# PEER stage: a twelfth gather-ring slot, a smaller dense-expert share (24 to 16 key rows) with its weight table moved, and a new order of dense and transpose work around each weigh step on TensorE

A Trainium2 kernel in raw Bass, reviewed for correctness before it was run.

## The reference

~~~python
import math
import jax, jax.numpy as jnp
from jax import lax
import numpy as np
D_MODEL = 2048
BATCH = 1
SEQ = 256
DEPTH = 1
DEC_BATCH = 8
DEC_SEQ = 1
PAST_LEN = 2048
PAGE_SIZE = 128
GLA_HEADS = 4
GLA_DK = (D_MODEL // 2) // GLA_HEADS
GLA_DV = D_MODEL // GLA_HEADS
GLA_RANK = 16
GLA_TAU = 16
GLA_CHUNK = 64
CONV_DIM = D_MODEL
CONV_WIDTH = 3
PEER_HEADS = 8
N_KEYS = 128
N_EXPERTS = N_KEYS * N_KEYS
PEER_TOPK = 16
DQ_HALF = 128
PEER_BLOCK = 128
EPS = 1e-6
W_IN_WIDTHS = (GLA_HEADS * GLA_DK, GLA_HEADS * GLA_DK, GLA_HEADS * GLA_DV, GLA_HEADS * GLA_DV,
               GLA_RANK, CONV_DIM, CONV_DIM, CONV_DIM, D_MODEL, D_MODEL)
D_IN = sum(W_IN_WIDTHS)
kernel_name = "gla_shortconv_peer_hybrid_step"
def rmsnorm(x, g):
    xf = x.astype(jnp.float32)
    xf = xf * lax.rsqrt(jnp.mean(xf * xf, axis=-1, keepdims=True) + EPS)
    return (xf * g.astype(jnp.float32)).astype(x.dtype)
def gla_chunked(q, k, v, loga, s0):
    B, L, H, DK = q.shape
    DV = v.shape[-1]
    C = math.gcd(L, GLA_CHUNK)
    n = L // C
    def to_chunks(t):
        return t.astype(jnp.float32).reshape(B, n, C, H, t.shape[-1]).transpose(1, 0, 3, 2, 4)
    qs, ks, vs, gs = to_chunks(q), to_chunks(k), to_chunks(v), to_chunks(loga)
    causal = jnp.tril(jnp.ones((C, C), dtype=bool))
    def step(S, inp):
        qc, kc, vc, gc = inp
        b = jnp.cumsum(gc, axis=2)
        diff = b[:, :, :, None, :] - b[:, :, None, :, :]
        decay = jnp.exp(jnp.where(causal[None, None, :, :, None], diff, -jnp.inf))
        attn = jnp.einsum('bhid,bhjd,bhijd->bhij', qc, kc, decay)
        o = (jnp.einsum('bhij,bhjv->bhiv', attn, vc)
             + jnp.einsum('bhid,bhdv->bhiv', qc * jnp.exp(b), S))
        bl = b[:, :, -1:, :]
        S_new = (jnp.exp(bl[:, :, 0, :])[..., None] * S
                 + jnp.einsum('bhjd,bhjv->bhdv', kc * jnp.exp(bl - b), vc))
        return S_new, o
    S_fin, o = lax.scan(step, s0.astype(jnp.float32), (qs, ks, vs, gs))
    o = o.transpose(1, 0, 3, 2, 4).reshape(B, L, H, DV)
    return o.astype(q.dtype), S_fin.astype(s0.dtype)
def peer(h, w_query, sub_keys, expert_u, expert_v):
    B, L, D = h.shape
    T = B * L
    ht = h.reshape(T, D)
    q = (ht @ w_query).reshape(T, PEER_HEADS, 2, DQ_HALF)
    s1 = jnp.einsum('thd,nd->thn', q[:, :, 0], sub_keys[0]).astype(jnp.float32)
    s2 = jnp.einsum('thd,nd->thn', q[:, :, 1], sub_keys[1]).astype(jnp.float32)
    v1, i1 = lax.top_k(s1, PEER_TOPK)
    v2, i2 = lax.top_k(s2, PEER_TOPK)
    cand = (v1[..., :, None] + v2[..., None, :]).reshape(T, PEER_HEADS, PEER_TOPK * PEER_TOPK)
    cidx = (i1[..., :, None] * N_KEYS + i2[..., None, :]).reshape(T, PEER_HEADS, PEER_TOPK * PEER_TOPK)
    top, pos = lax.top_k(cand, PEER_TOPK)
    idx = jnp.take_along_axis(cidx, pos, axis=-1)
    g = jax.nn.softmax(top, axis=-1).astype(h.dtype)
    blk = math.gcd(T, PEER_BLOCK)
    nb = T // blk
    def one_block(args):
        xb, ib, gb = args
        u = jnp.take(expert_u, ib, axis=0)
        a = jnp.einsum('thkd,td->thk', u, xb)
        w = gb * jax.nn.gelu(a, approximate=False)
        vg = jnp.take(expert_v, ib, axis=0)
        return jnp.einsum('thk,thkd->td', w, vg)
    out = lax.map(one_block, (ht.reshape(nb, blk, D),
                              idx.reshape(nb, blk, PEER_HEADS, PEER_TOPK),
                              g.reshape(nb, blk, PEER_HEADS, PEER_TOPK)))
    return out.reshape(B, L, D)
def layer(x, s_gla, s_conv, norm1_g, w_in, w_alpha_up, b_alpha, gla_norm_g, conv_w, conv_b,
          w_out, norm2_g, w_query, sub_keys, expert_u, expert_v):
    B, L, _ = x.shape
    h = rmsnorm(x, norm1_g)
    p = h @ w_in
    points = []
    acc = 0
    for w in W_IN_WIDTHS[:-1]:
        acc += w
        points.append(acc)
    q, k, v, r, alr, cb, cc, cx, ga, gb = jnp.split(p, points, axis=-1)
    loga = jax.nn.log_sigmoid((alr @ w_alpha_up + b_alpha).astype(jnp.float32)) / GLA_TAU
    q = q.reshape(B, L, GLA_HEADS, GLA_DK) * (GLA_DK ** -0.5)
    k = k.reshape(B, L, GLA_HEADS, GLA_DK)
    v = v.reshape(B, L, GLA_HEADS, GLA_DV)
    loga = loga.reshape(B, L, GLA_HEADS, GLA_DK)
    o, s_gla_new = gla_chunked(q, k, v, loga, s_gla)
    o = rmsnorm(o, gla_norm_g.reshape(GLA_HEADS, GLA_DV))
    y_a = jax.nn.silu(r) * o.reshape(B, L, GLA_HEADS * GLA_DV)
    u = cc * cx
    buf = jnp.concatenate([s_conv.astype(u.dtype), u], axis=1)
    z = conv_b
    for j in range(CONV_WIDTH):
        z = z + buf[:, j:j + L] * conv_w[j]
    y_b = cb * z
    s_conv_new = buf[:, L:]
    m = jax.nn.sigmoid(ga) * y_a + jax.nn.sigmoid(gb) * y_b
    x = x + m @ w_out
    x = x + peer(rmsnorm(x, norm2_g), w_query, sub_keys, expert_u, expert_v)
    return x, s_gla_new, s_conv_new.astype(s_conv.dtype)
def setup_inputs(seed: int = 0) -> dict:
    key = jax.random.key(seed)
    ks = jax.random.split(key, 20)
    nrm = jax.random.normal
    f32 = jnp.float32
    return {
        "x_prompt": nrm(ks[0], (BATCH, SEQ, D_MODEL), f32),
        "x_sample": nrm(ks[1], (DEC_BATCH, DEC_SEQ, D_MODEL), f32),
        "state_gla": 0.5 * nrm(ks[2], (DEPTH, DEC_BATCH, GLA_HEADS, GLA_DK, GLA_DV), f32),
        "state_conv": nrm(ks[3], (DEPTH, DEC_BATCH, CONV_WIDTH - 1, CONV_DIM), f32),
        "norm1_g": 1.0 + 0.02 * nrm(ks[4], (DEPTH, D_MODEL), f32),
        "w_in": nrm(ks[5], (DEPTH, D_MODEL, D_IN), f32) * D_MODEL ** -0.5,
        "w_alpha_up": nrm(ks[6], (DEPTH, GLA_RANK, GLA_HEADS * GLA_DK), f32) * GLA_RANK ** -0.5,
        "b_alpha": 1.0 + 0.1 * nrm(ks[7], (DEPTH, GLA_HEADS * GLA_DK), f32),
        "gla_norm_g": 1.0 + 0.02 * nrm(ks[8], (DEPTH, GLA_HEADS * GLA_DV), f32),
        "conv_w": nrm(ks[9], (DEPTH, CONV_WIDTH, CONV_DIM), f32) * CONV_WIDTH ** -0.5,
        "conv_b": 0.02 * nrm(ks[10], (DEPTH, CONV_DIM), f32),
        "w_out": nrm(ks[11], (DEPTH, D_MODEL, D_MODEL), f32) * D_MODEL ** -0.5,
        "norm2_g": 1.0 + 0.02 * nrm(ks[12], (DEPTH, D_MODEL), f32),
        "w_query": nrm(ks[13], (DEPTH, D_MODEL, PEER_HEADS * 2 * DQ_HALF), f32) * D_MODEL ** -0.5,
        "sub_keys": nrm(ks[14], (DEPTH, 2, N_KEYS, DQ_HALF), f32) * DQ_HALF ** -0.5,
        "expert_u": nrm(ks[15], (DEPTH, N_EXPERTS, D_MODEL), f32) * D_MODEL ** -0.5,
        "expert_v": 0.1 * nrm(ks[16], (DEPTH, N_EXPERTS, D_MODEL), f32),
        "norm_f_g": 1.0 + 0.02 * nrm(ks[17], (D_MODEL,), f32),
    }
def reference(x_prompt, x_sample, state_gla, state_conv, norm1_g, w_in, w_alpha_up, b_alpha,
              gla_norm_g, conv_w, conv_b, w_out, norm2_g, w_query, sub_keys, expert_u, expert_v,
              norm_f_g):
    xp, xs = x_prompt, x_sample
    zero_gla = jnp.zeros((BATCH, GLA_HEADS, GLA_DK, GLA_DV), state_gla.dtype)
    zero_conv = jnp.zeros((BATCH, CONV_WIDTH - 1, CONV_DIM), state_conv.dtype)
    gla_p, conv_p, gla_s, conv_s = [], [], [], []
    for l in range(DEPTH):
        wts = (norm1_g[l], w_in[l], w_alpha_up[l], b_alpha[l], gla_norm_g[l], conv_w[l], conv_b[l],
               w_out[l], norm2_g[l], w_query[l], sub_keys[l], expert_u[l], expert_v[l])
        xp, sg, sc = layer(xp, zero_gla, zero_conv, *wts)
        gla_p.append(sg)
        conv_p.append(sc)
        xs, sg, sc = layer(xs, state_gla[l], state_conv[l], *wts)
        gla_s.append(sg)
        conv_s.append(sc)
    y_prompt = rmsnorm(xp, norm_f_g)
    y_sample = rmsnorm(xs, norm_f_g)
    return (y_prompt, y_sample, jnp.stack(gla_p), jnp.stack(conv_p), jnp.stack(gla_s), jnp.stack(conv_s))
_drawn_inputs = setup_inputs
def setup_inputs(seed=0):
    import zlib
    import numpy as np
    out = dict(_drawn_inputs(seed))
    spreads = {}
    factors = {'gla_norm_g': 8.0, 'conv_b': 5.646, 'norm2_g': 8.0, 'norm_f_g': 2.823}
    for name, (base, spread) in spreads.items():
        noise = np.random.default_rng([zlib.crc32(name.encode()), seed]).standard_normal(out[name].shape)
        drawn = base * np.exp(spread * noise) if base else spread * noise
        out[name] = __import__('jax').numpy.asarray(drawn.astype(out[name].dtype))
    for name, factor in factors.items():
        out[name] = (out[name] * factor).astype(out[name].dtype)
    return out
~~~

## The kernel before

This version passed the check below.

Parts that the change does not touch are left out, as marked.

~~~python
from contextlib import ExitStack
import concourse.bass as bass
from concourse import mybir
F32 = mybir.dt.float32
F32R = mybir.dt.float32r
BF16 = mybir.dt.bfloat16
U32 = mybir.dt.uint32
ALU = mybir.AluOpType
ACT = mybir.ActivationFunctionType
AX_X = mybir.AxisListType.X
P = 128
EPS = 1e-6
CHUNK = 128
TAU = 16.0
ONE = 1
NEG_BIG = -3.0e38
def hybrid_step(nc, x_prompt, x_sample, state_gla, state_conv, norm1_g, w_in, w_alpha_up, b_alpha,
                gla_norm_g, conv_w, conv_b, w_out, norm2_g, w_query, sub_keys, expert_u, expert_v,
                norm_f_g, y_prompt, y_sample, gla_prompt, conv_prompt, gla_sample, conv_sample):
    D = x_prompt.shape[2]
    TP, TS = x_prompt.shape[1], x_sample.shape[0]
    T = TP + TS
    KT = D // P
    H, DK, DV = state_gla.shape[2:]
    KD = DK // P
    HV = DV // P
    RANK = w_alpha_up.shape[1]
    NKEY = sub_keys.shape[2]
    PH, TOPK = 8, 16
    assert T == 2 * P + TS and KD == 2 and HV == 4 and TS * TOPK == P and NKEY == P
    COL_K = H * DK
    COL_V = 2 * H * DK
    COL_R = COL_V + H * DV
    COL_ALR = COL_R + H * DV
    COL_CB = COL_ALR + RANK
    COL_CC, COL_CX, COL_GA, COL_GB = (COL_CB + D * j for j in (1, 2, 3, 4))
    SIX = (COL_R, COL_GA, COL_CB, COL_CC, COL_CX, COL_GB)
    B_Q, B_K, B_V, B_SIX = 1, 1 + H * KD, 1 + 2 * H * KD, 1 + 2 * H * KD + KT
    SIX_PER_HEAD = 2 * 6 * 2
    B_OUT = B_SIX + H * SIX_PER_HEAD
    B_QRY = B_OUT + KT
    B_END = B_QRY + 2 * PH
    N_PAR = 6
    WARM = (16, 16, 4)
    STRIP = 32
    N_CONSTS, N_LATE_CONSTS = 25, 13
    N_LINKS = 18
    POSTS = 2 * 4 * 2
# ... lines 49 to 63 left out
    with ExitStack() as ctx:
# ... lines 65 to 68 left out
        def room(nbytes):
# ... lines 70 to 72 left out
            return at
        def size(shape, nbytes=4):
            n = nbytes
            for s in shape[1:]:
# ... lines 77 to 80 left out
        def sem(name):
            return ctx.enter_context(nc.semaphore(name))
# ... lines 83 to 128 left out
        S = sb("S", [P, KD, DV])
# ... lines 130 to 139 left out
        N_S = 8
# ... lines 141 to 165 left out
        bank = [ctx.enter_context(nc.psum_tensor(f"bank{b}", [P, 512], F32)) for b in range(8)]
        ACC, MISC, OB, KV0, KV1, OS = 0, 2, 3, 4, 5, 6
        N_BLK, N_SUM = 2 * PH, 9
# ... lines 169 to 199 left out
        idx_turned = sb("idx_turned", [P, 3, TOPK], U32)
        rstd_hj = sb("rstd_hj", [P, 2])
        pick_j = sb("pick_j", [P, PH, TS])
        picks = sb("picks", [P, 2, TOPK])
        wide = sb("wide", [P, 2, PH, TOPK])
        own = sb("own", [P, 2, PH, TOPK])
        own_s = sb("own_s", [P, 2, PH])
        idx_all = sb("idx_all", [P, N_BLK * TOPK], U32)
        g_all = sb("g_all", [P, N_BLK * TOPK])
        w_all = sb("w_all", [P, N_BLK * TOPK])
        idx_s = sb("idx_s", [P, PH], U32)
        g_s = sb("g_s", [P, PH])
        w_s = sb("w_s", [P, PH])
        x2_junk = sb_at("x2_junk", [P, 512], F32, where[0])
        weigher = [sb(f"weigher{s}", [P, TOPK, STRIP]) for s in range(2)]
        own32 = sb_at("own32", [P, 4, STRIP], F32, at_xsT)
        widened = [sb_at(f"widened{s}", [P, TS, TOPK], F32, at_act + (4 + 0) * size([P, D]) + s * size([P, P])) for s in range(2)]
        diag_s = [sb(f"diag_s{s}", [P, TS]) for s in range(PH)]
        RING = 11
        ring_at = ([at_act + 3 * size([P, D])] + [at_w + s * size([P, D]) for s in (2, 3)]
                   + [at_tok + s * size([P, D]) for s in range(3)] + [at_w + s * size([P, D]) for s in (0, 1)]
                   + [at_raw, at_qk + 2 * size([P, D]), at_sc + size([P, D])])
        ring = [sb_at(f"ring{s}", [P, D], F32, at) for s, at in enumerate(ring_at)]
        at_g_row = where[0]
        g_row = sb("g_row", [P, D])
        two = 2 * size([P, D])
        wq_at = (at_qk + size([P, D]), at_raw + two, at_raw, at_w, at_qk + size([P, D]), at_raw + two, at_raw,
                 at_qk + size([P, D]))
        wq = [sb_at(f"wq{h}", [P, KT, 2 * P], F32, wq_at[h]) for h in range(PH)]
        xs_rep = sb_at("xs_rep", [P, D], F32, at_g_row)
        gf_c = sb_at("gf_c", [P, 512], F32, at_head)
        y_junk = sb_at("y_junk", [P, 512], F32, at_sc)
        mod32 = sb_at("mod32", [P, STRIP], F32, at_spread + size([P, P]))
        same32 = sb_at("same32", [P, 4, STRIP], F32, at_spread)
        y_out_at = x2_tok
        N_SHARED = 24
        FIRST_SHARED = NKEY - N_SHARED
        LAST_PICKED = FIRST_SHARED * NKEY - 1
        N_DN, PART, GROUP = 4, 8, 16
        N_QUARTER, N_GRP, N_STEP = 4 * N_SHARED, 2 * P // GROUP, 2 * N_SHARED
        w_tab = sb_at("w_tab", [P, N_SHARED, 2 * P], F32, at_raw + size([P, D]))
        at_tab_end = at_raw + size([P, D]) + size([P, N_SHARED, 2 * P])
        rst_row = sb_at("rst_row", [P, 2 * P], F32, at_tab_end - size([P, 2 * P]))
        xn_s = sb_at("xn_s", [P, D], F32, at_tab_end - size([P, 2 * P]) - size([P, D]))
        rst_diag = sb_at("rst_diag", [P, 2, P], F32, at_raw + size([P, D]))
        all_ones = sb_at("all_ones", [P, P], F32, at_raw + size([P, D]) + size([P, 2 * P]))
        dn = [sb_at(f"dn{s}", [P, D], F32, at) for s, at in
              enumerate((at_w, at_w + size([P, D]), at_h2T, at_h2T + size([P, D])))]
        uT = [sb_at(f"uT{s}", [P, 4, P], F32, at_act + s * size([P, 4, P])) for s in range(4)]
        y0_sb = sb_at("y0_sb", [P, 4, 512], F32, at_act)
        where_oh = [at_h2T]
        def oh_room(name, shape, dt=BF16, nbytes=2):
            at = where_oh[0]
            where_oh[0] += (size(shape, nbytes) + 31) // 32 * 32
            assert where_oh[0] <= at_h2T + size([P, KT, T])
            return sb_at(name, shape, dt, at)
        key_num = oh_room("key_num", [P, 2, P], U32, 4)
        key_val = oh_room("key_val", [P, 2, P], F32, 4)
        keys_T = [oh_room(f"keys_T{t}", [P, 2, P]) for t in range(2)]
        g_T = [oh_room(f"g_T{t}", [P, P], F32, 4) for t in range(2)]
        g_rest = oh_room("g_rest", [P, 2, P], F32, 4)
        g_part = [oh_room(f"g_part{t}", [P, 3, P]) for t in range(2)]
        same_1 = [oh_room(f"same_1_{s}", [P, N_SHARED, GROUP]) for s in range(2)]
        oh1 = [oh_room(f"oh1_{s}", [P, 3, N_SHARED, GROUP]) for s in range(2)]
# ... lines 264 to 266 left out
        S_U, S_V = 12, 14
        ROWS = 4
        QUERIES = {1: (3, 4), 2: (5, 6), 3: (7,)}
        LEFT, RIGHT = (slice(3 * 512 + x * 256, 3 * 512 + (x + 1) * 256) for x in range(2))
        TILE_0, SAMPLES = [(0, j) for j in range(4)], [(2, 0)]
        Y_ORDER = SAMPLES + TILE_0 + [(1, j) for j in range(4)]
        TOTAL, TURNED, SCORED, SMALL, PICKED = 7, 0, 1, 2, (6, 4)
        def sum_bank(t, j):
            return (4 + j, j, 6)[t]
        def table_bank(g):
            return 5 + g % 2
        def rest_bank(i):
            return 4 + i % 2
        SELECT = {0: (1,), 1: (2, 3), 2: (4, 5), 3: (6,), 4: (7, 8), 5: (9, 10), 6: (11, 12), 7: (13, "samples"),
                  8: (14, 15)}
        SOFT_ORDER = [0] + [x for b in SELECT for x in SELECT[b]]
        ROWS_LAST, DENSE_U, TABLE, DENSE_V = 3, (4, 9), (9, 12), 12
        def spread_over(first, last, total, b, s):
            slots = TOPK * (last[0] - first[0]) + last[1] - first[1]
            at = TOPK * (b - first[0]) + s - first[1]
            return range(0) if not 0 <= at < slots else range(at * total // slots, (at + 1) * total // slots)
        def quarters_at(b, s):
            return spread_over((DENSE_U[0], 0), (DENSE_U[1], 0), N_QUARTER, b, s)
        def parts_at(b, s):
            return spread_over((TABLE[0], 4), (TABLE[1], 0), N_GRP * GROUP // PART, b, s)
        def step_at(b, s):
            return TOPK * (b - DENSE_V) + s if 0 <= TOPK * (b - DENSE_V) + s < N_STEP else None
        U_, V_, US_, VS_ = "u", "v", "us", "vs"
        turn_of, done_at = {}, {}
        n_by = {"dot": 0, "pe": 0}
        order_of, at_of = [], []
        for g in range(N_BLK + 1):
            for s in range(TOPK):
                at_of += [(g, s)] * ((g < N_BLK) + (g > 0) + (g in (S_U, S_V) and s % 2))
                if g < N_BLK:
                    order_of.append((U_, g, s, "dot"))
                if g > 0:
                    order_of.append((V_, g - 1, s, "pe"))
                if g == S_U and s % 2:
                    order_of.append((US_, 0, s // 2, "dot"))
                if g == S_V and s % 2:
                    order_of.append((VS_, 0, s // 2, "pe"))
        for n, (kind, g, s, who) in enumerate(order_of):
            n_by[who] += 1
            turn_of[kind, g, s] = n
            done_at[n] = (who, n_by[who])
        OPEN = {0: (0, 0), 1: (0, 0), 2: (0, 0), 3: (0, 0), 4: (0, 0), 5: (0, 0), 6: (1, 14), 7: (1, 14), 8: (3, 6),
                9: (4, 0), 10: (9, 7)}
        SHUT = {6: (3, 6), 7: (3, 6)}
        slot_of, before, last_in = [], [], {}
        for n in range(len(order_of)):
            free = [k for k in range(RING) if OPEN[k] <= at_of[n] < SHUT.get(k, (N_BLK + 1, 0))]
            k = min(free, key=lambda x: last_in.get(x, -1))
            slot_of.append(k)
            before.append(last_in.get(k))
            last_in[k] = n
        nth_in_slot = [slot_of[:n].count(slot_of[n]) for n in range(len(order_of))]
        def ring_slot(kind, g, s):
            return slot_of[turn_of[kind, g, s]]
        def landed(kind, g, s):
            n = turn_of[kind, g, s]
            return 16 * (nth_in_slot[n] + 1) + (16 * (H * KD * TS // N_S) if slot_of[n] >= 6 else 0)
        def eaten(kind, g, s):
            return done_at[turn_of[kind, g, s]][1]
        z_order = [("idx", 0), ("idx", 1)]
        for g in range(1, N_BLK + 1):
# ... lines 333 to 339 left out
        x_turned = nc.dram_tensor("x_turned", [P, KT, TP], F32, kind="Internal").ap()
        v_dram = nc.dram_tensor("v_samples", [TS, D], F32, kind="Internal").ap()
# ... lines 342 to 358 left out
        XS_SQUARED, XS_SUMMED, XS_SCALED, XS_TURNED, XS_UP, XS_HI, XS_LO = range(1, 8)
# ... lines 360 to 437 left out
        S_SCORED, S_WIDE, S_SPREAD, S_PICKED = range(1, 5)
# ... lines 439 to 445 left out
        RST_DIAG, RST_SPREAD, RST_ROW, RST_USED = 1, 2, 3, 4
# ... lines 447 to 461 left out
        WS_GELU, WS_READY = 1, 2
# ... lines 463 to 478 left out
        M = KD * TS
        S_BLOCKS = [[5 * (m // 4) + m % 4 + (m < 4 and i == 0) for m in range(M)] for i in range(2)]
        OS_BLOCKS = [[5, 9, 14, 19], [4, 9, 14, 19]]
# ... lines 482 to 485 left out
        FIRST_PARTS = [slice(0, 4), slice(4, 8), slice(8, KT)]
# ... lines 487 to 491 left out
        def _(sp):
# ... lines 493 to 506 left out
            for x in range(4):
                sp.dma_start(wau[STRIP * x:STRIP * x + RANK, :], w_alpha_up.rearrange("o r n -> (o r) n")).then_inc(wau_in, 16)
            for n in (2, 3):
                load(n, win[:, :, (n - 1) * P:n * P])
# ... lines 511 to 538 left out
            for j in range(KT):
                if j == 4:
                    sp.wait_ge(mm_done, B_OUT + 1)
                load(B_OUT + j, wout[:, :, j * P:(j + 1) * P])
            sp.wait_ge(cleared, 1)
            sp.dma_start(g_row[:], norm2_g.partition_broadcast(P).rearrange("p o d -> p (o d)")).then_inc(row_in, 16)
            sp.wait_ge(al_done, 2 * KT)
            sp.wait_ge(mm_done, B_OUT + 1)
            def load_query(h):
                sp.dma_start(wq[h][:], wqry[:, :, 2 * h * P:2 * (h + 1) * P]).then_inc(wq_in[h], 16)
            load_query(0)
            sp.wait_ge(lo_done, B_QRY - 1)
            load_query(1)
            sp.wait_ge(lo_done, B_QRY)
            load_query(2)
            sp.wait_ge(mm_done, B_QRY)
            load_query(3)
            for h, older in ((4, 0), (5, 1), (6, 2), (7, 4)):
                sp.wait_ge(mm_done, B_QRY + 2 * older + 2)
                load_query(h)
            def load_shared(table, a, slot):
                at = (FIRST_SHARED + a) * NKEY
                sp.dma_start(dn[slot][:], table[at:at + NKEY, :]).then_inc(dn_landed[slot], 16)
            for a in range(2):
                who, count = done_at[last_in[6 + a]]
# ... lines 564 to 566 left out
            for c in range(4):
                sp.dma_start(gf_c[c * STRIP:(c + 1) * STRIP, :], norm_f_g[c * 512:(c + 1) * 512].partition_broadcast(STRIP)).then_inc(row_in, 16)
            for a in range(2, N_SHARED):
                sp.wait_ge(du_tr, 4 * (a - 1))
                load_shared(eu, a, a % 2)
            sp.wait_ge(du_mm, N_QUARTER)
            for a in range(N_SHARED):
                if a >= N_DN:
                    sp.wait_ge(dv_mm, 4 * ((a - N_DN) // 2 + 1))
                elif a >= 2:
                    sp.wait_ge(t_mm, N_GRP * GROUP // PART)
# ... lines 578 to 581 left out
            for nth, (t, j) in enumerate(Y_ORDER):
                sp.wait_ge(y_ready, nth + 1 if nth < N_SUM - 1 else N_SUM + 2)
                rows = TS if t == 2 else STRIP
                for c in range(4 if nth < N_SUM - 1 else 2):
                    row0 = 0 if t == 2 else t * P + j * STRIP
                    out = (ys if t == 2 else yp)[row0:row0 + rows, c * 512:(c + 1) * 512]
                    sp.dma_start(out, y_out_at[c * STRIP:c * STRIP + rows, t, j * 512:(j + 1) * 512]).then_inc(y_out, 16)
            sp.wait_ge(y_out, 16 * 4 * N_SUM)
        @block.gpsimd
        def _(pool):
            g = nc.gpsimd
            n = 0
            def made(ins):
                nonlocal n
                n += 1
                ins.then_inc(consts, 1)
            def ones_where(out, pattern, base, mult, first=None):
                made(g.memset(out, 0.0))
                pool.wait_ge(consts, n)
                made(g.affine_select(out=out, in_=out, compare_op=ALU.not_equal, fill=1.0, base=base,
                                     pattern=pattern, channel_multiplier=mult))
# ... lines 603 to 605 left out
            for sign, base in ((-1, 0), (1, KT - 1)):
                pool.wait_ge(consts, n)
                made(g.affine_select(out=same, in_=same, compare_op=ALU.is_ge, fill=0.0, base=base,
                                     pattern=[[sign * KT, TS], [0, KT]], channel_multiplier=-sign))
            ones_where(eye8[:], [[1, TS], [-1, TS]], 0, 0)
            made(g.memset(causal[:], 1.0))
            pool.wait_ge(consts, n)
            made(g.affine_select(out=causal[:], in_=causal[:], compare_op=ALU.is_ge, fill=0.0, base=0,
                                 pattern=[[1, P]], channel_multiplier=-1))
            def sample_rows(m, pat, mult, width):
                made(g.memset(m[:], 1.0))
                pool.wait_ge(consts, n)
                made(g.affine_select(out=m[:], in_=m[:], compare_op=ALU.is_ge, fill=0.0, base=0,
                                     pattern=[[pat, width]], channel_multiplier=mult))
                pool.wait_ge(consts, n)
                made(g.affine_select(out=m[:], in_=m[:], compare_op=ALU.is_ge, fill=0.0, base=TOPK - 1,
                                     pattern=[[-pat, width]], channel_multiplier=-mult))
            sample_rows(gather8, -TOPK, 1, TS)
            made(g.memset(own16[:], 0.0))
            for j in range(TS):
                pool.wait_ge(consts, n)
                made(g.affine_select(out=own16[:], in_=own16[:], compare_op=ALU.not_equal, fill=1.0,
                                     base=-TOPK * j, pattern=[[-1, TOPK]], channel_multiplier=1))
            made(g.memset(same_h[:], 1.0))
            pool.wait_ge(consts, n)
            made(g.affine_select(out=same_h[:], in_=same_h[:], compare_op=ALU.is_ge, fill=0.0, base=0,
                                 pattern=[[-TS, PH]], channel_multiplier=1))
            pool.wait_ge(consts, n)
            made(g.affine_select(out=same_h[:], in_=same_h[:], compare_op=ALU.is_ge, fill=0.0, base=TS - 1,
                                 pattern=[[TS, PH]], channel_multiplier=-1))
            made(g.iota(iota16[:], pattern=[[1, TOPK]], base=0, channel_multiplier=0,
                        allow_small_or_imprecise_dtypes=True))
            assert n == N_CONSTS, n
            pool.wait_ge(rs_done, 1)
            for part, t in ((2, 0), (2, 1), (3, 0)):
                cols_ = slice(part * 512, (part + 1) * 512)
                g.tensor_scalar(x_tok[:, t, cols_], x_tok[:, t, cols_], rstd[:, t:t + 1], None,
                                ALU.mult).then_inc(xp_done, 1)
            part = slice(0, D // 2)
            pool.wait_ge(post_done, ONE + KT // 2)
            g.dma_start(v_dram[:, part], v_tok[0:TS, 2, part]).then_inc(v_out, 16)
            def load_v(n, x):
# ... lines 648 to 653 left out
            for z in range(2):
                pool.wait_ge(xt_out[z], 32)
            for step in range(N_S):
                load_s(step)
            part = slice(D // 2, D)
            pool.wait_ge(post_done, ONE + KT)
            g.dma_start(v_dram[:, part], v_tok[0:TS, 2, part]).then_inc(v_out, 16)
            pool.wait_ge(v_out, 32)
            for x in range(4):
                load_v(0, x)
            for step in range(H * M):
                j, k = s_pair(step % M)
                pool.wait_ge(s_new, ONE + step + 1)
                g.dma_start(st_out[:, step // M, k, j, :], s_ring[step % N_S][:]).then_inc(s_out[step % N_S], 16)
                if k == 1 and step // 8 + 1 < 2 * H:
                    load_v(step // 8 + 1, step % 4)
                if step >= 4 and step + 4 < H * M:
                    old = step - 4
                    pool.wait_ge(s_out[old % N_S], 16 * (old // N_S + 1))
                    pool.wait_ge(os_mm, ONE + old // 4 + 1)
                    load_s(old + N_S)
            for s in range(N_S):
                pool.wait_ge(s_out[s], 16 * (H * M // N_S))
            pool.wait_ge(head_done, ONE + H)
            g.dma_start(x2T[:, :, 0:TP], x_turned).then_inc(x2_in, 16)
            pool.wait_ge(cleared, 1)
            sample_rows(spread, 1, -TOPK, P)
            made(g.memset(same_j[:], 0.0))
            for h in range(PH):
                pool.wait_ge(consts, n)
                made(g.affine_select(out=same_j[:].rearrange("p (j r) -> p j r", j=TS),
                                     in_=same_j[:].rearrange("p (j r) -> p j r", j=TS),
                                     compare_op=ALU.not_equal, fill=1.0, base=-TS * h,
                                     pattern=[[-1, TS], [0, TOPK]], channel_multiplier=1))
            made(g.iota(iota_key[:], pattern=[[1, P]], base=0, channel_multiplier=0,
                        allow_small_or_imprecise_dtypes=True))
            assert n == N_CONSTS + N_LATE_CONSTS, n
            def free_slot(n):
                if before[n] is None:
                    if slot_of[n] in (3, 4, 5):
                        pool.wait_ge(x2_turned, 12)
                    if slot_of[n] in (6, 7, 8, 9):
                        pool.wait_ge(mm_done, {6: B_QRY + 8, 7: B_QRY + 8, 8: B_QRY + 14, 9: B_END}[slot_of[n]])
                    if slot_of[n] == 10:
                        pool.wait_ge(retrieved, N_BLK + 2)
                else:
                    who, count = done_at[before[n]]
                    if who == "dot":
                        pool.wait_ge(u_used, count)
                    else:
                        pool.wait_ge(pe_used, count)
            def fetch(table, kind, g_, s, idx):
                n = turn_of[kind, g_, s]
                free_slot(n)
                last = LAST_PICKED if kind in (U_, V_) else NKEY * NKEY - 1
                g.indirect_dma_start(ring[slot_of[n]][:], None, table, bass.IndirectOffsetOnAxis(ap=idx, axis=0),
                                     bounds_check=last, oob_is_err=False).then_inc(ring_in[slot_of[n]], 16)
            for b in range(N_BLK + 1):
                if b < N_BLK:
                    pool.wait_ge(retrieved, b + 2 if b else 1)
                if b == S_U:
                    pool.wait_ge(s_step, S_PICKED)
                for s in range(TOPK):
                    if b == 0 and s == 8:
                        pool.wait_ge(retrieved, 2)
                    if b == 1 and s == 0 or b > 1 and s == 0:
                        pool.wait_ge(z_read, nth_z("idx", b - 1) + 1)
                    if b < N_BLK:
                        fetch(eu, U_, b, s, idx_all[:, b * TOPK + s:b * TOPK + s + 1])
# ... lines 723 to 729 left out
        def _(act):
# ... lines 731 to 772 left out
            act.sem_inc(hi_done, 1)
            act.wait_ge(mm_done, 1)
            a.activation(alr[:], bank[ACC][:, 0:T], ACT.Copy).then_inc(acc_read, 1)
            hi(2)
# ... lines 777 to 786 left out
            def qkv_block(n0, i, L, out):
                act.wait_ge(mm_done, n0 + 1 + i * L)
                if n0 + 2 < B_QRY:
                    hi(n0 + 2, i, L)
# ... lines 791 to 842 left out
            for i in range(H):
                for b in range(SIX_PER_HEAD):
                    n0 = B_SIX + i * SIX_PER_HEAD + b
                    cg, t, half = b // 12, (b // 2) % 6, b % 2
                    src = bank[ACC + n0 % 2][:, 0:T]
                    act.wait_ge(mm_done, n0 + 1)
                    if n0 < B_OUT - 1:
                        hi(n0 + 2)
# ... lines 851 to 896 left out
                act.dma_start(stp_out[:, i, :, :], S[:]).then_inc(S_out, 16)
            act.wait_ge(mm_done, B_OUT)
            for k in range(0, KT, 2):
                act.wait_ge(m_ready, 2 * (k // (KT // H) + 1))
                a.activation(act_hi[:, k:k + 2, :], mT[:, m_at(k):m_at(k) + 2, :], ACT.Copy).then_inc(ah_done, 2)
            for b in range(KT):
                n0 = B_OUT + b
                act.wait_ge(mm_done, n0 + 1)
                if n0 + 2 < B_QRY:
                    hi(n0 + 2)
# ... lines 907 to 929 left out
            def query_out(n0):
                half, h = (n0 - B_QRY) % 2, (n0 - B_QRY) // 2
                act.wait_ge(mm_done, n0 + 1)
                src = bank[ACC + n0 % 2]
                a.activation(q_s[:, half, h, :], src[:, TP:T], ACT.Copy).then_inc(q_s_ready, 1)
                mine = slice(0 if h else P, TP)
                a.activation(stage[n0 % 2][:, mine], src[:, mine], ACT.Copy).then_inc(acc_read, 1)
            def scores_out(half):
                act.wait_ge(sc_mm, half + 1)
                a.activation(sc[:, 1, 0, half, :], bank[MISC + (B_QRY + half) % 2][:, P:TP], ACT.Copy).then_inc(sc_ready, 1)
            def query_head(h):
                n0 = B_QRY + 2 * h
# ... lines 942 to 1000 left out
            def scored_out(m):
                act.wait_ge(du_mm, 4 * m + 4)
                a.activation(w_tab[:, m, :], bank[SCORED][:, 0:TP], ACT.Gelu).then_inc(du_gelu, 1)
            def picks_out(t):
                act.wait_ge(pick_step, pick_count("turned", t))
                a.activation(keys_T[t][:], bank[PICKED[t]][:, 0:2 * P].rearrange("p (m t) -> p m t", m=2), ACT.Copy)
                a.activation(g_T[t][:], bank[PICKED[t]][:, 2 * P:3 * P], ACT.Copy).then_inc(pick_step, 1)
            for b in range(1, N_BLK + 1):
                for s in range(TOPK):
                    if s == 0:
# ... lines 1011 to 1022 left out
                        if b == DENSE_U[1]:
                            act.wait_ge(du_mm, N_QUARTER)
                            for j in range(4):
                                act.wait_ge(pe_used, eaten(V_, PH - 1, 4 * j + 3))
                                a.activation(y0_sb[:, j, :], bank[sum_bank(0, j)][:], ACT.Copy).then_inc(y0_ready, 1)
                    for i in quarters_at(b, s):
                        turned_out(i)
# ... lines 1030 to 1048 left out
                    if b == N_BLK - 1 and s == 4:
                        act.wait_ge(dv_merged, N_STEP)
                        y_squares(TILE_0)
                    if b == N_BLK - 1 and s == 7:
# ... lines 1053 to 1064 left out
        def _(dve):
# ... lines 1066 to 1493 left out
            R = PH * TS
# ... lines 1495 to 1608 left out
            for b in range(N_BLK + 1):
                for s in range(TOPK):
# ... lines 1611 to 1666 left out
                    if b == ROWS and s in (9, 12):
                        if s == 9:
                            dve.wait_ge(mm_done, B_END)
                        row_tile(1 if s == 9 else 2)
                    if b == 8 and s == 9:
                        sample_own()
                    if b == 9 and s == 13:
                        v.tensor_reduce(mod32[:], ident[:].rearrange("p (c j) -> p j c", c=4), AX_X, ALU.add).then_inc(masks, 1)
                        dve.wait_ge(masks, 2)
                        v.tensor_copy(same32[:], mod32[:].unsqueeze(1).broadcast_to([P, 4, STRIP])).then_inc(masks, 1)
                    if b == S_V + 1 and s == 3:
                        y_means(0, SAMPLES)
# ... lines 1679 to 1687 left out
            dve.wait_ge(y_ss, N_SUM)
            v.tensor_tensor(y_out_at[:, 1, 3 * 512:4 * 512], bank[sum_bank(1, 3)][:], gf_c[:], ALU.mult).then_inc(y_ready, 1)
            y_means(5, [(1, 3)])
            dve.wait_ge(y_root, 6)
# ... lines 1692 to 1697 left out
        def _(pe):
# ... lines 1699 to 1716 left out
            def rank_rows(g):
# ... lines 1718 to 1727 left out
                if g == KT // 4 - 1:
                    ins.then_inc(mm_done, 1)
            def first_queries():
                for n, part in enumerate(FIRST_PARTS):
                    pe.wait_ge(lo_half, n + 1)
                    for k in range(KT)[part]:
# ... lines 1734 to 1736 left out
                        ins = mm(out, w_lo[1][:, k, :], act_hi[:, k, :], start=False, stop=(k == KT - 1))
                ins.then_inc(mm_done, 1)
            def warm(n):
                for _ in range(n):
                    mm(bank[7][:, 0:P], ident[:], ident[:], start=True, stop=True)
            def project(n0, ks=range(KT), parts_from=None):
                if 0 in ks:
                    pe.wait_ge(lo_done, n0 + 1)
# ... lines 1745 to 1754 left out
                if KT - 1 in ks:
                    ins.then_inc(mm_done, 1)
            def to_tokens(n0, i=0, L=0):
                pe.wait_ge(acc_read, ONE + n0 + 1 + i * L)
# ... lines 1759 to 1808 left out
            FIRST, REST = range(0, KT // 2), range(KT // 2, KT)
# ... lines 1810 to 1864 left out
            def project_merged():
                pe.wait_ge(raw_in[B_OUT % 4], 16 * raw_slot(B_OUT)[1])
                pe.wait_ge(acc_read, ONE + B_OUT - 1)
                for k in range(KT):
                    if k % (KT // H) == 0:
                        pe.wait_ge(m_ready, 2 * (k // (KT // H) + 1))
                    ins = mm(bank[ACC + B_OUT % 2][:, 0:T], raw[B_OUT % 4][:, k, :], mT[:, m_at(k), :],
                             start=(k == 0), stop=(k == KT - 1))
                ins.then_inc(mm_done, 1)
            def turn_u():
                pe.wait_ge(u_read, H * HV)
# ... lines 1876 to 1881 left out
            def query(n0, ks):
# ... lines 1883 to 1889 left out
                if KT - 1 in ks:
                    ins.then_inc(mm_done, 1)
            def scores(h):
                n0 = B_QRY + 2 * h
# ... lines 1894 to 1922 left out
            def weigh(b, s):
# ... lines 1924 to 1926 left out
                if b % PH == 0 and s % 4 == 0:
                    if t == 1 and j == 0:
                        pe.wait_ge(du_copied, N_QUARTER)
                        pe.wait_ge(du_gelu, N_SHARED)
                    begin_sum(t, j)
                pe.wait_ge(ring_in[k], landed(V_, b, s))
# ... lines 1933 to 1947 left out
            def y_totals(nth, parts):
# ... lines 1949 to 1954 left out
                mm(bank[TOTAL][:, 32 + n:32 + n + len(parts)], same32[:].rearrange("p c j -> p (c j)"),
                   y_sq[:, n:n + len(parts)], start=True, stop=True).then_inc(y_total, 1)
            def turn_quarter(i):
                m, q = divmod(i, 4)
                if q == 0:
# ... lines 1960 to 1975 left out
                ins.then_inc(du_mm, 1)
            def turn_picks(t):
                pe.wait_ge(pick_step, pick_count("keys", t))
                pe.wait_ge(y0_ready, 4)
                for m, src in enumerate((key_val[:, 0, :], key_val[:, 1, :], g_all[:, t * P:(t + 1) * P])):
                    ins = tr(bank[PICKED[t]][:, m * P:(m + 1) * P], src, ident[:])
                ins.then_inc(pick_step, 1)
            def table(u):
                g, x0 = divmod(u * PART, GROUP)
                pe.wait_ge(oh_ready, u + 1)
                if x0 == 0 and g >= 2:
                    pe.wait_ge(t_used, g - 1)
                for x in range(PART):
                    cols_ = slice((x0 + x) * N_SHARED, (x0 + x + 1) * N_SHARED)
                    for m in range(3):
                        ins = mm(bank[table_bank(g)][:, cols_], oh2[u % 2][:, x, :], oh1[g % 2][:, m, :, x0 + x],
                                 start=(m == 0), stop=(m == 2))
                ins.then_inc(t_mm, 1)
            def dense(i):
                pair, j = divmod(i, 4)
                both = (2 * pair, 2 * pair + 1)
                if i == 0:
                    pe.wait_ge(t_used, N_GRP)
                if j == 0:
                    for m in both:
                        pe.wait_ge(dn_landed[m % N_DN], dn_loads(m, "v"))
                for t in (1, 0):
                    if t == 0 and i >= 2:
                        pe.wait_ge(dv_merged, i - 1)
                    toks = slice(t * P + j * STRIP, t * P + (j + 1) * STRIP)
                    out = bank[sum_bank(1, j) if t else rest_bank(i)]
                    for m in both:
                        for c in range(4):
                            ins = mm(out[c * STRIP:(c + 1) * STRIP, :], w_tab[:, m, toks], dn[m % N_DN][:, c * 512:(c + 1) * 512],
                                     start=(t == 0 and m == both[0]), stop=(t == 0 and m == both[1]))
                ins.then_inc(dv_mm, 1)
            every_k = range(KT)
            pe.wait_ge(par_ready, 3)
            one, rest = slice(0, P), slice(P, T)
            def tile_query(half, ks):
                n0 = B_QRY + half
                if 0 in ks:
                    pe.wait_ge(wq_in[0], 16)
                    pe.wait_ge(acc_read, ONE + n0 - 1)
                for k in ks:
                    if half == 0:
                        pe.wait_ge(h2T_ready, k + 1)
                    ins = mm(bank[ACC + n0 % 2][:, one], wq[0][:, k, half * P:(half + 1) * P], h2T[:, k, one],
                             start=(k == 0), stop=(k == KT - 1))
                if KT - 1 in ks:
                    ins.then_inc(qa_mm, 1)
            def tile_scores(half):
                n0 = B_QRY + half
                pe.wait_ge(qa_read, half + 1)
                mm(bank[MISC + n0 % 2][:, one], stage[n0 % 2][:, one], keysT[:, half, :], start=True, stop=True).then_inc(sca_mm, 1)
            def rest_query(half):
                n0 = B_QRY + half
                pe.wait_ge(qa_read, half + 1)
                for k in range(KT):
                    ins = mm(bank[ACC + n0 % 2][:, rest], wq[0][:, k, half * P:(half + 1) * P], h2T[:, k, rest],
                             start=(k == 0), stop=(k == KT - 1))
                ins.then_inc(mm_done, 1)
            def rest_scores(half):
                n0 = B_QRY + half
# ... lines 2040 to 2066 left out
            rest_query(1)
            for half in range(2):
                rest_scores(half)
            turn_z("idx", 0)
            for h in range(1, 3):
                for half in range(2):
                    query(B_QRY + 2 * h + half, every_k)
                scores(h)
            R = PH * TS
            pe.wait_ge(x2_read, 12)
            for b in range(1, N_BLK + 1):
                for s in range(TOPK):
                    if s == 0:
                        if b == 1:
                            turn_z("idx", 1)
                        turn_z("w", b - 1)
                        if b == PH + 1:
                            pe.wait_ge(s_step, S_PICKED)
                    weigh(b - 1, s)
                    for i in quarters_at(b, s):
                        turn_quarter(i)
                        if i:
                            score_quarter(i - 1)
                        if i == N_QUARTER - 1:
                            score_quarter(i)
                    if b == TABLE[0] and s in (2, 12):
                        turn_picks(s // 12)
                    for u in parts_at(b, s):
                        table(u)
                    if step_at(b, s) is not None:
                        dense(step_at(b, s))
                    if b == ROWS_LAST and s == 11:
                        pe.wait_ge(rst_step, RST_DIAG)
                        pe.wait_ge(acc_read, ONE + B_END)
                        for t in range(2):
                            ins = mm(bank[0][:, t * P:(t + 1) * P], all_ones[:], rst_diag[:, t, :], start=True, stop=True)
                        ins.then_inc(rst_step, 1)
                    if s == 10 and b + 1 < N_BLK:
                        turn_z("idx", b + 1)
                    if b == S_V and s % 2:
                        weigh_s(s // 2)
                    if b == S_V + 1 and s == 2:
                        y_totals(0, SAMPLES)
                    if b == N_BLK - 1 and s == 6:
                        y_totals(1, TILE_0)
                    if b == N_BLK and s in (5, 9, 13, 15):
                        j = (s - 5) // 4 if s < 15 else 3
                        y_totals(2 + j, [(1, j)])
                    for m, h in enumerate(QUERIES.get(b, ())):
# ... lines 2116 to 2145 left out
_INS = ["x_prompt", "x_sample", "state_gla", "state_conv", "norm1_g", "w_in", "w_alpha_up", "b_alpha",
        "gla_norm_g", "conv_w", "conv_b", "w_out", "norm2_g", "w_query", "sub_keys", "expert_u", "expert_v",
        "norm_f_g"]
def kernel(**inputs):
# ... lines 2150 to 2154 left out
    for name in _INS:
        x = np.ascontiguousarray(inputs[name])
        arrays[f"in_{name}"] = x
        args.append(nc.dram_tensor(f"in_{name}", x.shape, mybir.dt.from_np(x.dtype), kind="ExternalInput").ap())
    xp, xs, sg, sc = (inputs[n].shape for n in _INS[:4])
    outs = [xp, xs, (sg[0], xp[0], *sg[2:]), (sc[0], xp[0], *sc[2:]), sg, sc]
    for n, shape in enumerate(outs):
        args.append(nc.dram_tensor(f"out_{n}", tuple(shape), F32, kind="ExternalOutput").ap())
# ... lines 2163 to 2166 left out
~~~

## The change

The change moves eight key rows of experts from the dense path back to the gather path and spends the freed 8 KiB per partition on one more ring slot, so that gathers can run further ahead. The weight table and its early lodgers `rst_diag` and `all_ones` move up by one row buffer, and the table's end stays where it was. On TensorE, the first transposed quarter and the tile-1 half of each dense step now come before the weigh of that step. This gives the PE work while it would otherwise wait for a gathered row.

~~~diff
--- before.py
+++ after.py
@@ -214,12 +214,12 @@
         weigher = [sb(f"weigher{s}", [P, TOPK, STRIP]) for s in range(2)]
         own32 = sb_at("own32", [P, 4, STRIP], F32, at_xsT)
         widened = [sb_at(f"widened{s}", [P, TS, TOPK], F32, at_act + (4 + 0) * size([P, D]) + s * size([P, P])) for s in range(2)]
         diag_s = [sb(f"diag_s{s}", [P, TS]) for s in range(PH)]
-        RING = 11
+        RING = 12
         ring_at = ([at_act + 3 * size([P, D])] + [at_w + s * size([P, D]) for s in (2, 3)]
                    + [at_tok + s * size([P, D]) for s in range(3)] + [at_w + s * size([P, D]) for s in (0, 1)]
-                   + [at_raw, at_qk + 2 * size([P, D]), at_sc + size([P, D])])
+                   + [at_raw, at_qk + 2 * size([P, D]), at_sc + size([P, D]), at_raw + size([P, D])])
         ring = [sb_at(f"ring{s}", [P, D], F32, at) for s, at in enumerate(ring_at)]
         at_g_row = where[0]
         g_row = sb("g_row", [P, D])
         two = 2 * size([P, D])
@@ -231,19 +231,19 @@
         y_junk = sb_at("y_junk", [P, 512], F32, at_sc)
         mod32 = sb_at("mod32", [P, STRIP], F32, at_spread + size([P, P]))
         same32 = sb_at("same32", [P, 4, STRIP], F32, at_spread)
         y_out_at = x2_tok
-        N_SHARED = 24
+        N_SHARED = 16
         FIRST_SHARED = NKEY - N_SHARED
         LAST_PICKED = FIRST_SHARED * NKEY - 1
         N_DN, PART, GROUP = 4, 8, 16
         N_QUARTER, N_GRP, N_STEP = 4 * N_SHARED, 2 * P // GROUP, 2 * N_SHARED
-        w_tab = sb_at("w_tab", [P, N_SHARED, 2 * P], F32, at_raw + size([P, D]))
-        at_tab_end = at_raw + size([P, D]) + size([P, N_SHARED, 2 * P])
+        w_tab = sb_at("w_tab", [P, N_SHARED, 2 * P], F32, at_raw + 2 * size([P, D]))
+        at_tab_end = at_raw + 2 * size([P, D]) + size([P, N_SHARED, 2 * P])
         rst_row = sb_at("rst_row", [P, 2 * P], F32, at_tab_end - size([P, 2 * P]))
         xn_s = sb_at("xn_s", [P, D], F32, at_tab_end - size([P, 2 * P]) - size([P, D]))
-        rst_diag = sb_at("rst_diag", [P, 2, P], F32, at_raw + size([P, D]))
-        all_ones = sb_at("all_ones", [P, P], F32, at_raw + size([P, D]) + size([P, 2 * P]))
+        rst_diag = sb_at("rst_diag", [P, 2, P], F32, at_raw + 2 * size([P, D]))
+        all_ones = sb_at("all_ones", [P, P], F32, at_raw + 2 * size([P, D]) + size([P, 2 * P]))
         dn = [sb_at(f"dn{s}", [P, D], F32, at) for s, at in
               enumerate((at_w, at_w + size([P, D]), at_h2T, at_h2T + size([P, D])))]
         uT = [sb_at(f"uT{s}", [P, 4, P], F32, at_act + s * size([P, 4, P])) for s in range(4)]
         y0_sb = sb_at("y0_sb", [P, 4, 512], F32, at_act)
@@ -310,9 +310,9 @@
             n_by[who] += 1
             turn_of[kind, g, s] = n
             done_at[n] = (who, n_by[who])
         OPEN = {0: (0, 0), 1: (0, 0), 2: (0, 0), 3: (0, 0), 4: (0, 0), 5: (0, 0), 6: (1, 14), 7: (1, 14), 8: (3, 6),
-                9: (4, 0), 10: (9, 7)}
+                9: (4, 0), 10: (9, 7), 11: (3, 6)}
         SHUT = {6: (3, 6), 7: (3, 6)}
         slot_of, before, last_in = [], [], {}
         for n in range(len(order_of)):
             free = [k for k in range(RING) if OPEN[k] <= at_of[n] < SHUT.get(k, (N_BLK + 1, 0))]
@@ -691,10 +691,10 @@
             def free_slot(n):
                 if before[n] is None:
                     if slot_of[n] in (3, 4, 5):
                         pool.wait_ge(x2_turned, 12)
-                    if slot_of[n] in (6, 7, 8, 9):
-                        pool.wait_ge(mm_done, {6: B_QRY + 8, 7: B_QRY + 8, 8: B_QRY + 14, 9: B_END}[slot_of[n]])
+                    if slot_of[n] in (6, 7, 8, 9, 11):
+                        pool.wait_ge(mm_done, {6: B_QRY + 8, 7: B_QRY + 8, 8: B_QRY + 14, 9: B_END, 11: B_QRY + 14}[slot_of[n]])
                     if slot_of[n] == 10:
                         pool.wait_ge(retrieved, N_BLK + 2)
                 else:
                     who, count = done_at[before[n]]
@@ -1990,26 +1990,26 @@
                     for m in range(3):
                         ins = mm(bank[table_bank(g)][:, cols_], oh2[u % 2][:, x, :], oh1[g % 2][:, m, :, x0 + x],
                                  start=(m == 0), stop=(m == 2))
                 ins.then_inc(t_mm, 1)
-            def dense(i):
+            def dense(i, t):
                 pair, j = divmod(i, 4)
                 both = (2 * pair, 2 * pair + 1)
-                if i == 0:
+                if t == 1 and i == 0:
                     pe.wait_ge(t_used, N_GRP)
-                if j == 0:
+                if t == 1 and j == 0:
                     for m in both:
                         pe.wait_ge(dn_landed[m % N_DN], dn_loads(m, "v"))
-                for t in (1, 0):
-                    if t == 0 and i >= 2:
-                        pe.wait_ge(dv_merged, i - 1)
-                    toks = slice(t * P + j * STRIP, t * P + (j + 1) * STRIP)
-                    out = bank[sum_bank(1, j) if t else rest_bank(i)]
-                    for m in both:
-                        for c in range(4):
-                            ins = mm(out[c * STRIP:(c + 1) * STRIP, :], w_tab[:, m, toks], dn[m % N_DN][:, c * 512:(c + 1) * 512],
-                                     start=(t == 0 and m == both[0]), stop=(t == 0 and m == both[1]))
-                ins.then_inc(dv_mm, 1)
+                if t == 0 and i >= 2:
+                    pe.wait_ge(dv_merged, i - 1)
+                toks = slice(t * P + j * STRIP, t * P + (j + 1) * STRIP)
+                out = bank[sum_bank(1, j) if t else rest_bank(i)]
+                for m in both:
+                    for c in range(4):
+                        ins = mm(out[c * STRIP:(c + 1) * STRIP, :], w_tab[:, m, toks], dn[m % N_DN][:, c * 512:(c + 1) * 512],
+                                 start=(t == 0 and m == both[0]), stop=(t == 0 and m == both[1]))
+                if t == 0:
+                    ins.then_inc(dv_mm, 1)
             every_k = range(KT)
             pe.wait_ge(par_ready, 3)
             one, rest = slice(0, P), slice(P, T)
             def tile_query(half, ks):
@@ -2081,11 +2081,17 @@
                             turn_z("idx", 1)
                         turn_z("w", b - 1)
                         if b == PH + 1:
                             pe.wait_ge(s_step, S_PICKED)
+                    quarters = quarters_at(b, s)
+                    for i in quarters[:1]:
+                        turn_quarter(i)
+                    if step_at(b, s) is not None:
+                        dense(step_at(b, s), 1)
                     weigh(b - 1, s)
-                    for i in quarters_at(b, s):
-                        turn_quarter(i)
+                    for i in quarters:
+                        if i != quarters[0]:
+                            turn_quarter(i)
                         if i:
                             score_quarter(i - 1)
                         if i == N_QUARTER - 1:
                             score_quarter(i)
@@ -2093,9 +2099,9 @@
                         turn_picks(s // 12)
                     for u in parts_at(b, s):
                         table(u)
                     if step_at(b, s) is not None:
-                        dense(step_at(b, s))
+                        dense(step_at(b, s), 0)
                     if b == ROWS_LAST and s == 11:
                         pe.wait_ge(rst_step, RST_DIAG)
                         pe.wait_ge(acc_read, ONE + B_END)
                         for t in range(2):
~~~

## The check

The check is the build for the chip, then a run in the instruction-level simulator with its race detector on. The run must end, and the outputs must be finite and agree with the reference within bounds. The ways it can end:

A. it passes
B. a data race: two accesses to the same memory (SBUF, PSUM or DRAM) that nothing orders, a PSUM bank conflict among them
C. a semaphore race: a wait that different increments can meet, or an increment or clear that is not ordered with a wait and can change what the wait sees
D. deadlock or hang: instructions wait on each other for ever, whether the build finds the cycle, the simulator stops, or the run times out
E. NaN or inf turns up in an output or on the way
F. wrong values: finite, but they differ from the reference by more than the check allows
G. a read of memory that was never written or still holds another tile's data, or an access out of bounds
H. the build refuses the kernel: no space, an operand or instruction that the hardware rules do not allow, or a check of the builder such as low-precision accumulation
I. the chip stops the program with an error

## The review, before the run

**Memory layout.** `size([P, D])` is 8 KiB per partition and `w_tab` shrinks from 24 to 16 KiB. It now spans `at_raw`+16K to +32K, so `at_tab_end`, `rst_row` (+31K) and `xn_s` (+23K to +31K) do not move. Slot 11 takes +8K to +16K, the second half of `wq[6]`. `free_slot` holds its first fetch for `mm_done` at `B_QRY + 14`, when heads 0 to 6 are projected, exactly as for slot 8. `rst_diag` and `all_ones` go to +16K to +17.5K, formerly `wq[5]`, whose last read precedes that of `wq[6]`. `w_tab` rows 0 and 1 overwrite them only after `du_mm`, which follows the rst matmuls in PE order.

**Skipped rows.** Indices above `LAST_PICKED` = 14335 leave stale bytes in a slot. Slot 11 then holds finite `w_query` values, as slot 8 does, so a zero weight still gives zero.

**Slot semaphore.** `landed` adds 128 for every slot from 6 up, which matches the eight state transfers on each of `N_S = 8` semaphores. Slot 11 would need the sixth of those eight. The list itself is not shown, but eight leave room.

**Ring order.** Slots 8 and 11 open together at (3,6). Slots 6 and 7 still shut there, so `last_in[6+a]`, which gates the first `dn` loads, is unchanged.

**Quarters.** 64 quarters over 80 steps gives none or one per step. Quarter 0 falls at (4,1) and quarter 63 at (8,15), where both final `score_quarter` calls run. Slicing an empty range is harmless. `turn_quarter(i)` needs the copy of quarter i-1, from an earlier step, and a `dn` load gated on `du_tr` of older quarters. Neither needs the weigh it now precedes. Old quarter 0 ran after the weigh at (4,0), so the new position is no earlier.

**Dense steps.** `N_STEP` = 32 covers blocks 12 and 13. Tile-1 partials go to banks 0 to 3 with `start=False`. `begin_sum` opened those banks in block 9, so the order against `weigh` does not affect the sum. `dv_mm` rises once per step, on the t=0 half, after both halves in PE order. A reload gated on `dv_mm` 4 therefore cannot pass a t=1 read. The `dv_merged` wait still follows the weigh, and rest banks 4 and 5 alternate as before.

**Deadlock at (12,0).** PE now waits for `t_used` 16 before `weigh(11,0)`. Ten slots are live, and the order is U, V, U, V, US per two steps. With V(11,0) unread, the pool stalls at V(11,4), after U(12,4) has been fetched. The old order with nine slots stalled at U(12,5), also after U(12,4). VectorE gets equally far, so no new cycle appears. At (12,4) the `dn_landed` wait depends on `t_mm` 32, reached in block 11. Later pairs depend on `dv_mm` values four steps back.

**Sizes and numerics.** Table columns reach 16·16 = 256 of 512. One-hot rooms shrink, and keys 112 to 127 are exact in bf16. The same experts are summed by a different split.

**Least trusted place.** `xn_s` covered `w_tab` rows 15 to 22 and now covers rows 7 to 14. ScalarE's `scored_out` waits only on `du_mm`. Row 15 was due at about (7,6); row 7 is now due at about (6,9). `row_tile(2)`, which apparently fills `xn_s`, runs at (4,12). Its reader, presumably the spread into `xs_rep`, is not shown. It must sit before (6,9) in PE order, where `du_mm` then covers it. A reader between (6,9) and (7,6) would be a new race, but a read soon after the write, in block 5, is far likelier. `rst_row` stays under the last row, due at the end of block 8 as before.

Chances: A 80, B 8, C 2, D 4, E 1, F 3, G 1, H 1, I 0.

Forecast: A

## The result

The version passed the check. It also gave the right result on a Trainium2 chip.

## Which parts matter

Each of these was run through the same check:

- the change without its part at lines 218 to 221 (from `RING = 11`) of the kernel before: passed the check
- the change without its part at lines 695 to 696 (from `if slot_of[n] in (6, 7, 8, 9):`) of the kernel before: passed the check

## Why

**Slot 11 over query weights.** `wq[6]` sits at `at_raw` and is 16 KiB per partition, so slot 11 (+8K to +16K) is its second half. The pool's line `11: B_QRY + 14` waits until heads 0 to 6 are projected, which covers the last read of `wq[6]`.

The version without that `free_slot` part also passed, and the slot table shows why. At (3,6) the free list is 0 to 5, 8 and 11. Slots 8 and 11 are both unused, and `k = min(free, key=lambda x: last_in.get(x, -1))` takes the first of equals. The first fetch there, U(3,6), gets slot 8 and the next, V(2,6), gets slot 11. Slot 8's wait for the same count stands earlier in the same pool queue, so slot 11's own wait repeats it. Had slot 11 opened before slot 8, slot 8's wait would not have covered its first fetch (not run).

**Table and early lodgers moved together.** `w_tab` and `rst_diag` go to `at_raw + 2 * size([P, D])`, `all_ones` lies 1 KiB above that, and `at_tab_end` stays at +32K. Had `rst_diag` and `all_ones` stayed at +8K, a gather from (3,6) on could have overwritten them before PE reads them at (3,11). Had `w_tab` stayed, gathers would have landed in its first eight rows (neither run). The new home is that of `wq[5]`, whose last read precedes that of `wq[6]` in PE order. A writer that was safe over `wq[6]` by a wait on `mm_done` is therefore safe over `wq[5]`.

**`xn_s` under earlier table rows.** It stays at +23K to +31K but now lies under rows 7 to 14 instead of 15 to 22. Row 7 needs `du_mm` 32, and `score_quarter(31)` is issued with quarter 32 at (6,9). The check reported no race here. The lines that read `xn_s` are not printed, so their exact position is not settled.

**Slot semaphore.** For slots from 6 up, `landed` adds 16·(4·2·8 / 8) = 128 for the earlier state transfers. Slot 11 falls under the same rule. A semaphore without those increments would have left PE waiting for a count that never comes (not run).

**Split dense step.** Both waits that open a step, `t_used` and `dn_landed`, moved to the `t == 1` half, which precedes the `t == 0` half in PE order. `ins.then_inc(dv_mm, 1)` sits only on the later half, once per step, so 32 steps give 32. The Trainium skill's PSUM page states that matmuls start and complete in program order, so a `dn` reload gated on `dv_mm` cannot pass the tile-1 reads. Incrementing after each half would have doubled the count and released reloads too early (not run). Tile-1 partials use `start=False` on banks 0 to 3, which `begin_sum` opens in block 9, so adding before or after `weigh` gives the same sum up to rounding.

**Wait before weigh at (12,0).** PE waits for `t_used` 16 and only then reaches `weigh(11, 0)`. Ten slots are live, so the pool stalls at V(11,4), with U(12,0) to U(12,4) already fetched. The run ended, so whatever frees the last table group needs nothing from that weigh. The lines that raise `t_used` are not shown.

**Quarters.** 64 quarters over 80 steps give at most one per step, from (4,1) to (8,15). The slice `quarters[:1]` therefore takes all there is, and no order among several quarters is exercised.

**Independence of the ring slot.** The version that kept `RING = 11` passed. `range(RING)` then never reaches slot 11, so the smaller table, the moved places and the new PE order hold without it.

## On a chip

The race detector counts a PSUM bank conflict among the data races and reported none. The Trainium skill's PSUM page says that two engines meeting in one bank and quadrant on silicon raise an error and that colliding reads mostly get wrong data. This version also gave the right result on a Trainium2 chip; nothing shown says whether it is faster.

## The review in hindsight

The forecast of A was right. Two steps decided it. One was laying out `at_raw` in KiB, which showed slot 11 falling into the 8 KiB freed below the moved table. The other was following the split dense step: "`dv_mm` rises once per step, on the t=0 half, after both halves in PE order."

One step was correct but incomplete. The review says "`free_slot` holds its first fetch for `mm_done` at `B_QRY + 14`" and treats that line as the order. The version without it passed. The review also notes that "Slots 8 and 11 open together at (3,6)", and the tie rule of `min` over the free list shows slot 8 being taken first, with the same wait on the same queue. Joining those two facts would have shown the new wait to be redundant.

The place it trusted least, the span of `xn_s` now under rows 7 to 14, was a fair choice. The row numbers and the steps (6,9) and (7,6) check out.

## What to carry to other kernels

When a buffer is freed and its space given to a new ring slot, write every tenant of that region as a byte range with its first and last use, and check that each one either moved out or is ordered by a wait against the slot's writes. For each new gate, look for an earlier wait on the same queue that already covers it: the version without the new gate passed here because slot 8's wait came first, and a change of slot order could end that cover. When a step is split in two around other work, check that each wait stands before the first half that needs it and that the single increment comes after the last access it reports.
